# A change to a kernel

A Trainium2 kernel in raw Bass. Each change is traced through the code before it is run; then its result is given, and at the end why.

## The inputs

From the reference program:

~~~python
D_MODEL = 1024
BATCH = 1
SEQ = 512
DEPTH = 2
D_FF = 2816
MLSTM_HEADS = 4
MLSTM_HEAD_DIM = 64
MLSTM_WIDTH = MLSTM_HEADS * MLSTM_HEAD_DIM
MLSTM_CHUNK = 64
SSM_HEADS = 8
SSM_HEAD_DIM = 64
SSM_WIDTH = SSM_HEADS * SSM_HEAD_DIM
SSM_STATE = 128
SSM_GROUPS = 2
SSM_CONV = 4
SSM_CONV_DIM = SSM_WIDTH + 2 * SSM_GROUPS * SSM_STATE
SSM_CHUNK = 128
DIFF_HEADS = 4
DIFF_QK_DIM = 32
DIFF_V_DIM = 64
DIFF_WIDTH = DIFF_HEADS * DIFF_V_DIM
Q_BLOCK = 128
REL_BUCKETS = 32
REL_MAX_DIST = 128
D_MIX = MLSTM_WIDTH + SSM_WIDTH + DIFF_WIDTH
IN_SPLIT_SIZES = (MLSTM_WIDTH, MLSTM_WIDTH, MLSTM_WIDTH, MLSTM_WIDTH, MLSTM_HEADS, MLSTM_HEADS,
                  SSM_WIDTH, SSM_CONV_DIM, SSM_HEADS,
                  2 * DIFF_HEADS * DIFF_QK_DIM, 2 * DIFF_HEADS * DIFF_QK_DIM, DIFF_WIDTH)
D_IN = sum(IN_SPLIT_SIZES)
NORM_EPS = 1e-6
DEPTH_2 = 1
GRID_W = 64
CTX_LEN = 256
MIX_WIDTH = D_MODEL
DN_WIDTH = MIX_WIDTH // 2
DN_HEADS = 4
DN_HEAD_DIM = DN_WIDTH // DN_HEADS
def setup_inputs(seed=0):
    out = dict(first_inputs(seed))
    for name, value in second_inputs(seed + 1).items():
        if name != "x":
            out[name + "_2"] = value
    return out
def setup_inputs(seed=0):
    import zlib
    import numpy as np
    out = dict(_drawn_inputs(seed))
    spreads = {}
    factors = {'ssm_conv_b': 5.277,
     'ctx_2': 6.973,
     'c_ctx_2': 8.0,
     'b_mod_2': 8.0,
     'norm1_2': 8.0,
     'norm2_2': 8.0,
     'a_log_2': 3.73,
     'dn_norm_2': 8.0,
     'pool_scale_2': 4.297,
     'norm_f_2': 2.827}
    for name, (base, spread) in spreads.items():
        noise = np.random.default_rng([zlib.crc32(name.encode()), seed]).standard_normal(out[name].shape)
        drawn = base * np.exp(spread * noise) if base else spread * noise
        out[name] = __import__('jax').numpy.asarray(drawn.astype(out[name].dtype))
    for name, factor in factors.items():
        out[name] = (out[name] * factor).astype(out[name].dtype)
    return out
~~~

## The kernel

This version passes the check below. Parts that the changes do not touch are left out, as marked.

~~~python
import math
import numpy as np
import concourse.bass as bass
import concourse.mybir as mybir
from concourse.alu_op_type import AluOpType as ALU
F32 = mybir.dt.float32
FR = mybir.dt.float32r
U32 = mybir.dt.uint32
ACT = mybir.ActivationFunctionType
AX = mybir.AxisListType.X
T = 512
D = 1024
# ... lines 13 to 19 stand in the diff
SLOT = 2048
CONSTS = ["ident", "one", "b32", "GE", "GT", "LE", "LT", "NEGU", "I2"]
def const_arrays():
    p = np.arange(128)[:, None]
    j = np.arange(128)[None, :]
    c = {
        "ident": p == j, "one": np.ones((128, 128)), "b32": (p // 32 == j // 32) / 32.0,
        "GT": p > j, "LE": p <= j, "LT": p < j, "GE": p >= j,
        "NEGU": np.where(p <= j, 0.0, BIG), "I2": p % 64 == j % 64,
# ... lines 29 to 38 left out
    for g, w in enumerate((2, 4, 8, 16)):
# ... lines 40 to 58 left out
    out, at = {}, 0
# ... lines 60 to 63 left out
class Count:
    def __init__(self, nc, name, k):
        self.sem, self.n, self.value, self.k = nc.alloc_semaphore(name), 0, {}, k
    def tick(self, key, by=1):
        self.n += by
        assert self.value.setdefault(key, self.n) == self.n, key
        return self.sem, by
    def at(self, key):
        return self.sem, (self.value.get(key, 1) if self.k.counting else self.value[key])
# ... lines 73 to 75 left out
    def tick(self, key, by=1):
        return self.count.tick((self.name, key), by)
    def at(self, key):
        return self.count.at((self.name, key))
class Eng:
    def __init__(self, h):
        self.h, self.seen = h, {}
    def wait_ge(self, *points):
        for sem, v in points:
            if self.seen.get(sem.name, 0) < v:
                self.seen[sem.name] = v
                self.h.wait_ge(sem, v)
# ... lines 88 to 90 left out
class Ring:
    def __init__(self, k, name, slots, before=None):
        self.slots, self.count, self.released = slots, 0, {}
        self.landed = [k.count(f"{name}{i}") for i in range(len(slots))]
        self.before = before or {}
# ... lines 96 to 98 left out
    def place(self, n):
        return n % len(self.slots)
    def last(self, n):
        return n - len(self.slots)
    def free(self, e, n):
        i = self.place(n)
        if n >= len(self.slots):
            for c, key in self.released.get(self.last(n), ()):
                e.wait_ge(c.at(key))
        else:
            for c, key in self.before.get(i, ()):
                e.wait_ge(c.at(key))
    def load(self, e, n, src, w=SLOT):
        i = self.place(n)
        self.free(e, n)
        e.h.dma_start(self.slots[i][:, 0:w], src).then_inc(*self.landed[i].tick(n, 16))
    def at(self, n):
        return self.landed[self.place(n)].at(n)
    def slot(self, n, w=SLOT):
        return self.slots[self.place(n)][:, 0:w]
class Once(Ring):
    def __init__(self, k, name, slots, once, pairs):
        super().__init__(k, name, slots)
        self.both = {}
        self.wide = {a: k.at(k.where[slots[a][0].tensor.name] + slots[a][0].offset, 2 * SLOT) for a, b in pairs if self.joined(k, a, b)}
        self.turns = [i for p in pairs for i in p]
        assert sorted(self.turns + list(once)) == list(range(len(slots)))
    def joined(self, k, a, b):
        a, b = self.slots[a], self.slots[b]
        at = [k.where[x[0].tensor.name] + x[0].offset for x in (a, b)]
        return len(a) == len(b) == 1 and at[0] + SLOT == at[1]
    def place(self, n):
        m = n - len(self.slots)
        return n if m < 0 else self.turns[m % len(self.turns)]
    def last(self, n):
        m = n - len(self.slots)
        return self.turns[m] if m < len(self.turns) else n - len(self.turns)
    def load(self, e, n, src):
        i, c = self.place(n), 0
        self.free(e, n)
        for part in self.slots[i]:
            w = part.shape[1]
            e.h.dma_start(part, src[:, c:c + w]).then_inc(*self.landed[i].tick(n if c + w == SLOT else (n, c), 16))
            c += w
    def load_two(self, e, n, src):
        i = self.place(n)
        if n >= len(self.slots) and i in self.wide:
            self.free(e, n)
            self.free(e, n + 1)
            e.h.dma_start(self.wide[i], src).then_inc(*self.landed[i].tick(n, 16))
            self.both[n + 1] = n
        else:
            self.load(e, n, src[:, 0:SLOT])
            self.load(e, n + 1, src[:, SLOT:2 * SLOT])
    def at(self, n):
        n = self.both.get(n, n)
        return self.landed[self.place(n)].at(n)
    def chunk(self, n, c):
        if n >= len(self.slots):
            a = self.place(n & ~1)
            if a in self.wide:
                c += 4 * (n & 1)
                return self.wide[a][:, c * 512:c * 512 + 512]
        for part in self.slots[self.place(n)]:
# ... lines 163 to 187 left out
class Space:
    def __init__(self, *regions):
        self.regions, self.used = regions, [0] * len(regions)
    def get(self, n):
        n = (n + 7) // 8 * 8
        for i, r in enumerate(self.regions):
            if self.used[i] + n <= r.shape[1]:
                self.used[i] += n
                return r[:, self.used[i] - n:self.used[i]]
        raise MemoryError(n)
class Kernel:
# ... lines 199 to 205 stand in the diff
        self.ring = Ring(self, "w_landed", [al(SLOT) for _ in range(NSLOT)])
        self.kst = al(128 * len(CONSTS))
        self.K = {n: self.kst[:, i * 128:(i + 1) * 128] for i, n in enumerate(CONSTS)}
        self.CO = {n: i * 128 for i, n in enumerate(CONSTS)}
        self.sel = al(512)
        self.coff, cn = offsets(COLS)
        self.roff, rn = offsets(ROWS)
        self.cols, self.oms = al(cn), al(16)
        self.rowsf = al(max(rn, SLOT))
        self.rows = self.rowsf[:, 0:rn]
# ... lines 216 to 218 left out
        self.sw = v3(self.fr(al(1024)), 32)
        self.swh, self.swl = self.sw[:, :, 0:16], self.sw[:, :, 16:32]
        self.xT = v3(al(4096), 8)
        self.hTf = al(4096)
        self.hT = v3(self.hTf, 8)
        self.rstd = al(512)
        self.b4f = al(2048)
        self.bias4 = v3(self.b4f, 4)
        self.ctxS = v3(al(1024), 8)
        self.two = [al(512), al(512)]
# ... lines 229 to 234 stand in the diff
        self.hd = nc.dram_tensor("h_scratch", [T, D], F32)
        self.idd = nc.dram_tensor("idx_scratch", [1024], U32)
        self.vd = nc.dram_tensor("val_scratch", [1024], F32)
        self.Fd = nc.dram_tensor("F_scratch", [4, 128, 640], F32)
    def count(self, name):
        if name not in self.counts:
            self.counts[name] = Count(self.nc, name, self)
        return self.counts[name]
    def at(self, a, n, dt=F32):
        h = self.nc.alloc_sbuf_tensor_at(f"b{self.nbuf}", [128, n], dt, offset=MEM_AT + 4 * a)
        self.nbuf += 1
        self.where[h.name] = a
        return h[:, :]
    def al(self, n):
        if n >= 512:
# ... lines 250 to 256 stand in the diff
    def fr(self, ap):
        return self.at(self.where[ap.tensor.name] + ap.offset, ap.shape[1], FR)
    def parts(self, hi, lo, n=512):
        h, l = v3(self.fr(hi), 8), v3(self.fr(lo), 8)
        return lambda k: (h[:, k, 0:n], l[:, k, 0:n])
    def col(self, n, i=0, w=1):
        return self.cols[:, self.coff[n][0] + i:self.coff[n][0] + i + w]
    def row(self, n):
        return self.rows[:, self.roff[n][0]:self.roff[n][0] + self.roff[n][1]]
# ... lines 266 to 270 left out
class Stage:
    def __init__(self, k, kind, name):
        self.k, self.name = k, name
        self.P, self.S, self.V, self.G = (Part(k.count(f"{kind}_{n}"), name) for n in ("sums", "acts", "vecs", "pools"))
        self.ends = []
        self.two, self.nacc, self.rstd = k.two, k.nacc, k.rstd
        self.small_to = None
        self.lo = self.V
    def enter(self, e):
        for c, key in self.before.ends:
# ... lines 281 to 286 left out
    def __init__(self, kind, n, half, src, tag, nf=8):
        self.kind, self.n, self.half, self.src, self.tag, self.nf = kind, n, half, src, tag, nf
class Dense(Stage):
    after, presplit = None, False
# ... lines 291 to 294 left out
    def add(self, kind, src, w, tag, nf=8):
        n = self.k.ring.reserve(1)
        for half in range(2):
# ... lines 298 to 312 left out
    def load_sp(self, e, i):
        it = self.items[i]
        if it.half == 0:
            self.k.ring.load(e, it.n, *it.src)
    def views(self, i):
        it, u = self.items[i], (self.g0 + i) % 3
        slot = self.k.ring.slot(it.n, it.src[1])
# ... lines 320 to 328 left out
        it = self.items[i]
        return self.P.at(("sum", i + 1 if it.kind == "tok" and it.half == 0 else i))
    def split_act(self, e, i):
        hi, lo, src = self.views(i)
        e.wait_ge(self.k.ring.at(self.items[i].n))
# ... lines 334 to 339 left out
    def split_lo(self, e, i):
# ... lines 341 to 343 left out
        if self.items[i].half:
            self.k.ring.released[self.items[i].n] = [(self.lower(j), ("lo", j)) for j in (i - 1, i)]
# ... lines 346 to 360 left out
        half = self.items[i].half
# ... lines 362 to 407 left out
    def norm_act(self, e, bank, n):
        act(e, self.k.warm[:, 1:2], self.k.warm[:, 0:1], ACT.Sqrt)
        e.wait_ge(self.P.at("spread"))
        act(e, self.rstd[:, 0:n], bank[:, 0:n], ACT.Sqrt).then_inc(*self.S.tick("rstd"))
# ... lines 412 to 422 left out
    def scale_dve(self, e, n, src, dst, scale_col, shift_col=None, full=None, behind=()):
        r = self.rstd[:, 0:n]
        e.wait_ge(self.S.at("rstd"))
# ... lines 426 to 443 left out
    def small_pe(self, e, bank, w, n, src):
        W = self.k.sw[:, 8 * w:8 * w + 8, :]
# ... lines 446 to 469 left out
class Begin(Dense):
    def __init__(self, k):
        super().__init__(k, "begin", "start")
        self.items = []
        self.dma = {n: k.count(f"in_{n}") for n in ("cols", "k_const")}
        self.dx = [k.count(f"in_x{i}") for i in range(4)]
        self.ends = [(self.V, ("add", 7))]
# ... lines 477 to 480 left out
    def act(self, e):
        k, A, after = self.k, self.k.A, self.after
        e.h.dma_start(k.cols, A["cols"]).then_inc(*self.dma["cols"].tick(0, 16))
        for i in range(4):
            e.h.dma_start(k.xT[:, 2 * i:2 * i + 2, :], v3(A["xt"], 8)[:, 2 * i:2 * i + 2, :]).then_inc(*self.dx[i].tick(0, 16))
        e.h.dma_start(k.kst, A["k_const"]).then_inc(*self.dma["k_const"].tick(0, 16))
# ... lines 487 to 489 left out
        e.wait_ge(self.dma["cols"].at(0))
# ... lines 491 to 497 left out
    def dve(self, e):
        k, after = self.k, self.after
        e.h.memset(k.warm, 1.0).then_inc(*self.V.tick("warm"))
        after.split_dve(e, 0)
        e.wait_ge(self.dma["cols"].at(0))
# ... lines 503 to 509 left out
class Modulation(Stage):
    def __init__(self, k, host):
# ... lines 512 to 516 left out
        self.load = {}
        self.dma = {n: k.count(f"in_{n}") for n in ("k_oh", "rel_bias", "k_neg", "smallw", "rows", "F_out", "bias", "crow")}
        self.ends = [(self.V, "Ac"), (self.dma["F_out"], 0)]
    def consts(self, e):
        e.wait_ge(self.host.before.dma["k_const"].at(0), self.dma["rows"].at(0))
    def after_item(self, n):
        st = {5: [("begin", 0), ("small", 0)], 7: [("rel", 0)], 9: [("rel", 1), ("silu", 0)], 10: [("relout", 0)],
              72: [("MOD", 0)]}
        out = st.get(n, [])
        j, r = divmod(n - 11, 5)
        if 0 <= j < 12 and r < 4:
            if r % 2 == 0:
                self.load[2 * j + r // 2] = self.k.ring.reserve(1)
            out = out + [("mod", 4 * j + r)]
        return out
    def sp(self, e, name, i):
        k, A = self.k, self.k.A
        if name == "begin":
            for h in range(4):
                r = slice(32 * h, 32 * h + 32)
                e.h.dma_start(self.oh[r, :], A["k_oh"]).then_inc(*self.dma["k_oh"].tick(h - 3, 16))
                e.h.dma_start(self.rb[r, :], A["rel_bias"]).then_inc(*self.dma["rel_bias"].tick(h - 3, 16))
            e.h.dma_start(self.neg, A["k_neg"]).then_inc(*self.dma["k_neg"].tick(0, 16))
            e.h.dma_start(self.smw, A["smallw"]).then_inc(*self.dma["smallw"].tick(0, 16))
            e.h.dma_start(k.rows, A["rows"]).then_inc(*self.dma["rows"].tick(0, 16))
            e.h.dma_start(self.crow, A["crow"]).then_inc(*self.dma["crow"].tick(0, 16))
        elif name == "mod" and i % 2 == 0:
            self.k.ring.load(e, self.load[i // 2], self.k.A["wmod"][i // 2])
    def pe(self, e, name, i):
        k, B = self.k, self.k.bank
        if name == "rel":
            if i == 0:
                e.wait_ge(self.dma["k_oh"].at(0), self.dma["rel_bias"].at(0), self.host.S.at("rstd"))
# ... lines 550 to 558 left out
    def act(self, e, name, i):
        k, A = self.k, self.k.A
        if name == "small":
            e.wait_ge(self.dma["smallw"].at(0))
            e.h.copy(k.swh, v3(self.smw, 32)).then_inc(*self.S.tick("swh"))
        elif name == "silu":
            e.wait_ge(self.dma["crow"].at(0))
# ... lines 566 to 568 left out
    def dve(self, e, name, i):
# ... lines 570 to 579 left out
        elif name == "rel":
            c0, n = ((0, 512), (512, 128))[i]
            for h in range(4):
                e.wait_ge(self.P.at(("F", i, h)), self.dma["k_neg"].at(0))
# ... lines 584 to 588 left out
        elif name == "mod":
            n = self.load[i // 2]
            w = k.ring.slot(n)[:, 1024 * (i % 2):1024 * (i % 2) + 1024]
            e.wait_ge(k.ring.at(n), self.V.at("silu"))
# ... lines 593 to 598 left out
            if i % 2:
                k.ring.released[n] = [(self.V, ("mod", i, 1 if i < 16 else 0))]
# ... lines 601 to 610 left out
    def pool(self, e, name, i):
        k = self.k
        if name == "relout":
            e.wait_ge(self.V.at(("F", 1, 3)))
            e.h.dma_start(k.Fd.ap().rearrange("h p x -> p h x"), self.F).then_inc(*self.dma["F_out"].tick(0, 16))
            e.wait_ge(self.dma["F_out"].at(0))
            src = bass.AP(tensor=k.Fd, offset=127, ap=[[639, 128], [128 * 640, 4], [1, 512]])
            e.h.dma_start(k.bias4, src).then_inc(*self.dma["bias"].tick(0, 16))
# ... lines 619 to 685 left out
class Delta(Stage):
# ... lines 687 to 689 left out
    def __init__(self, k, name, nt, kT, Kt, Vt, qT, ab, O, groups, parts, al, host=None):
        super().__init__(k, "delta", name)
        self.ready, self.after = host is None, None
        self.nt, self.kT, self.Kt, self.Vt, self.qT, self.ab, self.O, self.host = nt, kT, Kt, Vt, qT, ab, O, host
        w8 = lambda: v3(k.al(8 * nt), nt)
        self.a, self.beta, self.x, self.e_, self.u, self.d = (w8() for _ in range(6))
        self.nb, self.eg, self.bt, self.tail, self.etot = (w8() for _ in range(5))
# ... lines 697 to 713 left out
        self.ends = [(self.V, (s, j, self.last)), (self.P, (s, j, "state")), (self.S, (s, j, "r")),
                     (self.G, (s, j, "mask"))]
# ... lines 716 to 754 left out
    def old(self, r, j):
# ... lines 756 to 759 left out
    def piece(self, step, j):
        return self.O[:, self.tile(step, j), (j % 4) * 128:(j % 4) * 128 + 128]
# ... lines 762 to 774 left out
    def half(self, j):
        return (0, 64) if j < 4 else (64, 0)
    def pe_step(self, e, name, r):
        k, P, S, V, G, K = self.k, self.P, self.S, self.V, self.G, self.k.K
# ... lines 779 to 781 left out
        if name == "cum":
            B = k.bank[7]
            if self.host:
                self.host.enter(e)
                e.wait_ge(self.host.S.at("rstd"))
# ... lines 787 to 795 left out
        for j in J if name not in self.SETUP else ():
            q = j % self.m
            B = self.B[q]
            if name == "ex":
                lam = K["LE"] if j < 4 else K["GE"]
                e.wait_ge((G if r and self.ready else V).at((s, j, "XB")))
                if r:
                    e.wait_ge(V.at((*self.old(r, j), "off")))
                else:
                    e.wait_ge(S.at("etot"))
                    if self.host is None and j < 4:
                        e.wait_ge(self.before.V.at(("pool", 3)), self.before.S.at(("mT", 3)))
                mm(e, B[:, 128:256], self.XB[q], lam).then_inc(*P.tick((s, j, "ex")))
            elif name == "kk":
                kh = self.kT[:, j % 4, self.cs(s, j)]
                e.wait_ge(S.at((s, j, "Ex")))
                if r:
                    e.wait_ge(V.at((*self.old(r, j), self.last)))
# ... lines 814 to 878 left out
        P, S, V = self.P, self.S, self.V
        R = (slice(0, 64), slice(64, 128))
        (L, M), (B, C) = ([x[j % self.m] for j in pair] for x in (self.LB, self.B))
        I, lo = self.AI[pair[0] % self.m // 2], 64 if lev < 4 else 128
# ... lines 883 to 899 left out
    def act_step(self, e, name, r):
        k, P, S, V = self.k, self.P, self.S, self.V
# ... lines 902 to 920 left out
        elif name == "cum":
            B = k.bank[7]
            e.wait_ge(P.at("cum"))
            act(e, self.eg, v3(B[:, 0:n8], nt), ACT.Exp).then_inc(*S.tick("eg"))
            act(e, self.tail, v3(B[:, n8:2 * n8], nt), ACT.Exp).then_inc(*S.tick("tail"))
            act(e, self.etot, v3(B[:, 2 * n8:3 * n8], nt), ACT.Exp).then_inc(*S.tick("etot"))
        for j in J if name not in self.SETUP else ():
# ... lines 928 to 932 left out
            elif name == "kk" and not self.ready:
# ... lines 934 to 936 left out
                if r:
                    e.wait_ge(P.at((*self.old(r, j), "state")))
# ... lines 939 to 963 left out
    def weights(self, e, r, j, part):
        K, s = self.k.K, self.rounds[r][0]
        if r:
            e.wait_ge(self.P.at((*self.old(r, j), "ex")))
        ts(e, self.XB[j % self.m], K["GT"] if j < 4 else K["LT"], self.sc(self.x, s, j), ALU.mult).then_inc(
            *part.tick((s, j, "XB")))
    def dve_step(self, e, name, r):
        k, P, S, V, G, K = self.k, self.P, self.S, self.V, self.G, self.k.K
# ... lines 972 to 1007 left out
        for j in J if name not in self.SETUP else ():
# ... lines 1009 to 1043 left out
            elif name == "Y" and not self.zero(s):
                e.wait_ge(P.at((s, j, "kS")))
                stt(e, self.R[q], B[:, 256:384], self.sc(self.eg, s, j), self.value(s, j), ALU.mult, ALU.subtract).then_inc(
                    *V.tick((s, j, "R")))
            elif name == "wu" and self.qT is not None:
                o = self.piece(s, j)
                e.wait_ge(S.at((s, j, "r")))
                stt(e, o, B[:, 384:512], self.sc(self.eg, s, j), o, ALU.mult, ALU.add).then_inc(*V.tick((s, j, "o1")))
# ... lines 1052 to 1064 left out
    def pool_step(self, e, name, r):
        k, S, G = self.k, self.S, self.G
# ... lines 1067 to 1086 left out
        elif name == "tr" and self.ready:
            h = self.HALVES[1]
            e.wait_ge(self.after.lower(r - 1).at(("lo", r - 1)) if r else self.after.G.at(("gate", 3)))
            for j in J:
                q = j % self.m
                e.wait_ge(self.V.at((s, j, "Q")))
                if r:
                    e.wait_ge(self.P.at((*self.old(r, j), "lev", 5)))
                tt(e, self.LB[q][h, 128:192], self.Q[q][h, h], k.K["I2"][h, 0:64], ALU.add).then_inc(*G.tick((s, j, "T", 0)))
        elif name == "lev0" and self.ready and self.kept(s):
            for j in J:
                q, c = j % self.m, slice((j % 4) * 128, (j % 4) * 128 + 128)
                K_ = self.Kt[:, self.tile(s, j), c]
                if r:
                    e.wait_ge(self.P.at((*self.old(r, j), "state")))
# ... lines 1102 to 1105 left out
class Context(Conv):
# ... lines 1107 to 1115 left out
        self.two, self.rstd = [al(256), al(256)], al(256)
# ... lines 1117 to 1121 left out
        self.dma = k.count("in_ctx")
        self.ends = [(self.V, "S0"), (self.S, ("turn", 3)), (self.P, ("turn", 3))]
# ... lines 1124 to 1148 left out
    def pe(self, e, name, i):
        k, P, S, V, B = self.k, self.P, self.S, self.V, self.k.bank
# ... lines 1151 to 1153 left out
        elif name == "small":
            e.wait_ge(self.host.S.at("rstd"))
# ... lines 1156 to 1176 left out
    def act(self, e, name, i):
        k, P, S, V, B = self.k, self.P, self.S, self.V, self.k.bank
        if name == "load":
            e.h.dma_start(self.cT, v3(k.A["ctxt"], 8)).then_inc(*self.dma.tick(0, 16))
# ... lines 1181 to 1196 left out
    def dve(self, e, name, i):
        k, P, S, V, B = self.k, self.P, self.S, self.V, self.k.bank
# ... lines 1199 to 1203 left out
        elif name == "scale":
            e.wait_ge(S.at("rstd"))
# ... lines 1206 to 1208 left out
            stt(e, t, self.cT[:, i, :], k.Ac[:, i:i + 1], self.rstd, ALU.mult, ALU.mult).then_inc(*V.tick(("unshifted", i)))
# ... lines 1210 to 1226 left out
class FFN(Dense):
# ... lines 1228 to 1254 left out
        self.ends = [(self.V, ("add", 7)), (self.P, ("sum", self.mine[-1]))]
# ... lines 1256 to 1269 left out
    def sp(self, e):
        for name, i in self.steps():
            if name == "sum":
                if i == 1 and self.before.name == "start":
                    e.wait_ge(self.before.dx[0].at(0))
# ... lines 1275 to 1309 left out
    def pre_act(self, e, k):
        e.wait_ge(self.before.x_there(k))
# ... lines 1312 to 1319 left out
    def pe(self, e):
        k, P, S, V = self.k, self.P, self.S, self.V
        for name, i in self.steps():
            if name == "guest":
                self.guest.pe(e, *i)
            elif name == "norm":
                if self.before.name == "start":
                    e.wait_ge(self.before.dma["k_const"].at(0))
                self.norm_pe(e, k.bank[7], 512, self.before.V.at(("add", 7)))
            elif name == "sum":
# ... lines 1330 to 1337 left out
                elif self.before.name[:3] == "ffn":
                    e.wait_ge(self.before.read(self.before.mine[n - 4]))
# ... lines 1340 to 1352 left out
        k, P, S, V = self.k, self.P, self.S, self.V
# ... lines 1354 to 1386 left out
    def dve(self, e):
        k, P, S, V = self.k, self.P, self.S, self.V
        self.enter(e)
        for name, i in self.steps():
# ... lines 1391 to 1403 left out
            elif name == "read" and tag[0] == "gate":
                f = tag[1]
                e.wait_ge(P.at(("sum", i)), S.at("rstd"))
                if f >= 2:
                    e.wait_ge(V.at(("silu", f - 2)))
                tt(e, self.g[f % 2], self.bank(i)[:, :], k.rstd, ALU.mult).then_inc(*V.tick(("g", f)))
            elif name == "read" and tag[0] == "up":
# ... lines 1411 to 1415 left out
                tt(e, t, t, k.rstd, ALU.mult).then_inc(*V.tick(("scaled", f)))
# ... lines 1417 to 1431 left out
class Mixer(Dense):
# ... lines 1433 to 1492 left out
        self.ends = [(self.V, ("add", 7)), (self.P, ("sum", len(self.items) - 1))]
# ... lines 1494 to 1506 left out
    def pre_act(self, e, c):
# ... lines 1508 to 1510 left out
        e.wait_ge(self.before.x_there(c))
# ... lines 1512 to 1525 left out
    def raw_read(self, e, i):
        e.wait_ge(self.P.at(("sum", i)), self.V.at("xzero"))
        tt(e, self.put(i), self.k.bank[self.bank(i)][:, :], self.k.rstd, ALU.mult).then_inc(*self.V.tick(("put", i, 0)))
# ... lines 1529 to 1568 left out
        for which, h in self.SSM.get(i, ()):
# ... lines 1570 to 1663 left out
        kind, blk, half = self.items[i].tag
# ... lines 1665 to 1691 left out
    def pe(self, e):
        k, P, S, V, G, K, B = self.k, self.P, self.S, self.V, self.G, self.k.K, self.k.bank
        for name, i in self.steps():
# ... lines 1695 to 1768 left out
            elif name == "mA":
                h, r0 = i, (i % 2) * 64
                qh, kh = self.qk[r0:r0 + 64, h // 2, :], self.qk[r0:r0 + 64, 2 + h // 2, :]
# ... lines 1772 to 1898 left out
    def wide(self, s):
# ... lines 1900 to 1905 left out
        half = self.items[i].half
# ... lines 1907 to 1921 left out
        k, P, S, V, B = self.k, self.P, self.S, self.V, self.k.bank
# ... lines 1923 to 1955 left out
        P, S, V, B = self.P, self.S, self.V, self.k.bank
# ... lines 1957 to 1974 left out
        P, S, V, B = self.P, self.S, self.V, self.k.bank
# ... lines 1976 to 1995 left out
    def act(self, e):
        k, P, S, V, G, B = self.k, self.P, self.S, self.V, self.G, self.k.bank
        self.enter(e)
        for name, i in self.steps():
# ... lines 2000 to 2148 left out
            elif name == "parts":
                e.wait_ge(P.at(("turn", {0: 1, 6: 7}.get(i, i))))
# ... lines 2151 to 2170 left out
    def dve(self, e):
        k, P, S, V, K, B, G = self.k, self.P, self.S, self.V, self.k.K, self.k.bank, self.G
        self.enter(e)
        for name, i in self.steps():
# ... lines 2175 to 2329 left out
            elif name == "sS":
                e.wait_ge(P.at(("sS", i)), S.at("wexp"))
                e.h.tensor_copy(self.St[:, 0, :], self.wide(0)).then_inc(*V.tick(("S", i, 1)))
                for t in (1, 2):
                    new, old = self.St[:, t, :], self.St[:, t - 1, :]
                    e.wait_ge(V.at(("S", i, t)))
                    tt(e, v3(new, 4), v3(old, 4), self.per_head(self.eT, t, i), ALU.mult).then_inc(*V.tick(("kept", i, t)))
                    e.wait_ge(V.at(("kept", i, t)))
                    tt(e, new, self.wide(t), new, ALU.add).then_inc(*V.tick(("S", i, t + 1)))
            elif name == "sI":
                e.wait_ge(P.at(("sI", i)), S.at("wexp"))
                for t in range(1, 4):
                    s = self.St[:, t - 1, :]
                    tt(e, v3(s, 4), v3(self.wide(t - 1), 4), self.per_head(self.eL, t, i), ALU.mult).then_inc(
# ... lines 2344 to 2375 left out
        V, S, l = self.V, self.S, self.l
# ... lines 2377 to 2383 left out
            e.h.tensor_reduce(ms, sq, AX, ALU.add).then_inc(*V.tick((which, "sum")))
# ... lines 2385 to 2399 left out
        k, V, G, S = self.k, self.V, self.G, self.S
# ... lines 2401 to 2458 left out
        k, S, V = self.k, self.S, self.V
# ... lines 2460 to 2467 left out
        S, V = self.S, self.V
# ... lines 2469 to 2472 left out
        k, P, S, V, B = self.k, self.P, self.S, self.V, self.k.bank
# ... lines 2474 to 2496 left out
class Mixer2(Conv):
# ... lines 2498 to 2504 left out
        self.gate, self.ab = v3(al(2048), 4), v3(al(64), 4)
# ... lines 2506 to 2508 left out
        self.utf, self.rawf = al(2048), al(2064)
# ... lines 2510 to 2520 left out
        self.dma, self.dma_inv = k.count("in_poolw"), k.count("in_inv")
# ... lines 2522 to 2530 left out
        self.ends = [(self.V, "O"), (self.S, ("mT", 3)), (self.P, ("pool", 3))]
# ... lines 2532 to 2541 left out
        for i, it in enumerate(self.items):
# ... lines 2543 to 2585 left out
        it = self.items[i]
        return self.P.at(("half", i + 1) if it.kind == "tok" and it.half == 0 else ("sum", i))
    def tok_pe(self, e, i, bank, src, ready):
        half = self.items[i].half
# ... lines 2590 to 2602 left out
        it = self.items[i]
        return 2 * it.tag[1] + it.half
    def tok_to(self, i):
        kind, blk, half = self.items[i].tag
# ... lines 2607 to 2611 left out
    def box_pe(self, e, g, bank, bx):
        wide = sorted(range(4), key=lambda t: self.reach(g, t).start - self.reach(g, t).stop)
        for part in (self.uhi4, self.ulo4):
            for t in wide:
                first = part is self.uhi4 and t == wide[0]
                c = slice(0, 512) if first else self.reach(g, t)
                p = mm(e, bank[:, c], part[:, t, g, :], bx[:, t, c], first, part is self.ulo4 and t == wide[3])
        return p
    def cut(self, i):
        _, blk, half = self.items[i].tag
        return slice(2 * half, 2 * half + 2), slice(2 * (blk % 2), 2 * (blk % 2) + 2)
    def box_act(self, e, g):
        e.wait_ge(self.k.ring.at(self.nbox + g))
        e.h.copy(self.bx[g], v3(self.k.ring.slot(self.nbox + g), 4)).then_inc(*self.S.tick(("bx", g)))
# ... lines 2626 to 2629 left out
    def pe(self, e):
        k, P, S, V, B = self.k, self.P, self.S, self.V, self.k.bank
        self.enter(e)
        for name, i in self.steps():
            if name == "norm":
                self.norm_pe(e, B[7], 512, self.before.V.at(("add", 7)))
            elif name == "sum" and i == 0:
                self.pair_pe(e)
            elif name == "sum" and i > 1:
# ... lines 2639 to 2644 left out
                else:
                    old = [j for j in range(i) if self.items[j].kind == "tok" and self.items[j].half == it.half]
                    if old:
                        e.wait_ge(V.at(("ulo", old[-1])) if self.items[old[-1]].tag[0] == "ut" else S.at(("tok", old[-1])))
# ... lines 2649 to 2661 left out
            elif name == "delta":
                e.wait_ge(V.at("small"))
                self.delta.pe_step(e, self.delta.SETUP[i], 0)
# ... lines 2665 to 2676 left out
            elif name == "box":
# ... lines 2678 to 2685 left out
                k.ring.released[n] = [(P, ("box", i))] + (self.delta.ends if i >= 2 else [])
            elif name == "pool":
                b = 2 * (i % 2) + 1
                e.wait_ge(S.at(("mT", i)), self.dma.at(0))
# ... lines 2690 to 2704 left out
    def act(self, e):
        k, P, S, V, B = self.k, self.P, self.S, self.V, self.k.bank
        self.enter(e)
        e.h.dma_start(self.poolw, k.A["poolw"]).then_inc(*self.dma.tick(0, 16))
        e.h.dma_start(k.b4f, k.A["k_inv"]).then_inc(*self.dma_inv.tick(0, 16))
        for name, i in self.steps():
# ... lines 2711 to 2718 left out
            elif name == "delta":
                self.delta.act_step(e, self.delta.SETUP[i], 0)
            elif name == "sum":
# ... lines 2722 to 2725 left out
                elif it.tag[0] == "gate":
# ... lines 2727 to 2738 left out
            elif name == "gate":
                e.wait_ge(S.at(("tok", self.last_gate - 1 + i // 2)), P.at("small_tr"))
                if i >= 2:
                    e.wait_ge(V.at(("gate", i - 2)))
                act(e, k.two[i % 2], self.gate[:, i, :], ACT.Tanh).then_inc(*S.tick(("gtanh", i)))
# ... lines 2744 to 2752 left out
    def dve(self, e):
        k, P, S, V, B = self.k, self.P, self.S, self.V, self.k.bank
# ... lines 2755 to 2757 left out
        for name, i in self.steps():
            if name == "split":
                self.split_dve(e, i)
            elif name == "norm":
                self.norm_dve(e, B[7], 512)
                self.split_dve(e, 2)
                e.wait_ge(S.at("rstd"))
                for c in range(9):
                    if c < 8:
                        if c > 1:
                            e.wait_ge(V.at(("h", c - 2)))
                        stt(e, k.two[c % 2], k.xT[:, c, :], k.A1[:, c:c + 1], k.rstd, ALU.mult, ALU.mult).then_inc(
# ... lines 2770 to 2779 left out
            elif name == "delta":
                e.wait_ge(V.at("small_tr"))
                self.delta.dve_step(e, self.delta.SETUP[i], 0)
# ... lines 2783 to 2789 left out
            elif name == "gate":
                t, g = k.two[i % 2], self.gate[:, i, :]
                e.wait_ge(S.at(("gtanh", i)))
                stt(e, g, t, 1.0, g, ALU.add, ALU.mult).then_inc(*V.tick(("gate", i)))
# ... lines 2794 to 2801 left out
            elif name == "O":
                e.wait_ge(P.at(("turn", 7)))
                e.h.memset(self.O.rearrange("p a b -> p (a b)"), 0.0).then_inc(*V.tick("O"))
                self.delta.dve_step(e, "first", 0)
# ... lines 2806 to 2811 left out
class MixerOut(Dense):
    def __init__(self, k, m, delta):
        super().__init__(k, "outb", "outb")
        self.m, self.nt, self.delta = m, 4, delta
        self.ms = k.oms
        at = k.where[m.O.tensor.name]
# ... lines 2818 to 2821 left out
        self.dma = k.count("in_router")
        tail = k.at(k.where[k.sw.tensor.name], 1024)
        cut = lambda a: [k.fr(a[:, 512 * i:512 * i + 512]) for i in range(a.shape[1] // 512)]
        self.ohi = (cut(k.hTf[:, 1024:2048]) + cut(k.hTf[:, 3072:4096]) + cut(k.hTf[:, 2048:3072]) +
                    cut(m.qkf[:, 2048:3072]))
        self.olo = cut(m.qkf[:, 0:2048]) + cut(k.hTf[:, 0:1024]) + cut(tail)
        self.units()
        self.items = []
        for blk in range(4):
            self.add("fm", k.A["wout2"][0, blk], SLOT, ("out", blk))
        self.number()
        self.ends = [(self.V, ("add", 7)), (self.P, ("sum", 7))]
# ... lines 2834 to 2841 left out
    def piece(self, c):
        return self.m.O[:, c // 4, 128 * (c % 4):128 * (c % 4) + 128]
    def final(self, c):
        t, h = c // 4, c % 4
        return self.delta.V.at((t, h, "out") if t >= 2 else (3 - t, 4 + h, "out"))
    def during(self, r, name):
        if r < 3:
            return {"ex": [("gate", 0)] if r == 0 else [], "wu": [("hi", r)], "state": [("lo", r)]}.get(name, [])
        return {"kk": [("square", 1)], "tr": [("square", 2)], "lev0": [("root", 1)], "lev5": [("scale", 1), ("pool", 0)],
                "Y": [("pool", 1)], "off": [("scale", 2)], "wu": [("pool", 2), ("pool", 3)]}.get(name, [])
# ... lines 2852 to 2874 left out
    def scale_piece(self, e, t):
        e.wait_ge(self.S.at(("root", 1 if t == 2 else t)), self.G.at(("gate", t)))
        for c in range(4 * t, 4 * t + 4):
            h = slice(128 * (c % 4), 128 * (c % 4) + 128)
            stt(e, self.piece(c), self.piece(c), self.ms[:, c:c + 1], self.m.gate[:, t, h], ALU.mult, ALU.mult).then_inc(
                *self.V.tick(("normed", c)))
    def early_act(self, e, name, i):
# ... lines 2882 to 2887 left out
        elif name == "pool":
            r = 2 if i < 2 else 3
            e.wait_ge(self.delta.P.at((r, self.delta.rounds[r][1][-1], "state" if i < 2 else "kS")))
# ... lines 2891 to 2896 left out
    def early_pool(self, e, name, i):
        if name == "gate":
            dn = v3(self.k.row("dn"), 1).to_broadcast([128, 4, 128])
            for t in range(4):
                g = v3(self.m.gate[:, t, :], 4)
                tt(e, g, g, dn, ALU.mult).then_inc(*self.G.tick(("gate", t)))
        elif name == "lo":
            self.split_pool(e, i)
        elif name == "pool":
            e.wait_ge(self.V.at(("normed", 11)), self.S.at(("yhi", 4 + i)))
            e.wait_ge(self.delta.G.at((3, self.delta.rounds[3][1][-1], "T", 0)))
# ... lines 2908 to 2919 left out
    def pe(self, e):
        k, P, S, V, B = self.k, self.P, self.S, self.V, self.k.bank
        for i in range(3):
            e.wait_ge(self.delta.V.at((3, 4 + i, "out")))
            if i == 2:
                self.enter(e)
                for c in range(4):
                    for t in range(4):
                        e.wait_ge(V.at(("normed", 4 * t + c)))
                        p = k.tr(e, B[c][:, t * 128:t * 128 + 128], self.m.O[:, t, c * 128:c * 128 + 128])
# ... lines 2930 to 2947 left out
    def act(self, e):
        k, P, S, V, B = self.k, self.P, self.S, self.V, self.k.bank
# ... lines 2950 to 2954 left out
        e.h.dma_start(self.wr, v3(k.A["smallw"][:, 384:512], 8)).then_inc(*self.dma.tick(0, 16))
# ... lines 2956 to 2967 left out
    def dve(self, e):
        k, P, S, V, B = self.k, self.P, self.S, self.V, self.k.bank
# ... lines 2970 to 2976 left out
        for i in range(8):
# ... lines 2978 to 2983 left out
            if i == 0:
                e.wait_ge(self.dma.at(0))
# ... lines 2986 to 2994 left out
class Experts(Dense):
    def __init__(self, k, m):
        super().__init__(k, "exp", "exp")
        al = k.al
        at = k.where[k.units.tensor.name]
        htf = k.at(at, 4096)
        self.ht, self.out = v3(htf, 4), v3(htf, 4)
# ... lines 3002 to 3008 left out
        assert k.top <= at + 6144
        k.reset(k.where[m.qkf.tensor.name])
        self.xe, self.xeT = al(1024), v3(al(1024), 8)
        later_a = al(2048)
        assert k.top <= k.where[m.gate.tensor.name]
        k.reset(k.where[m.gate.tensor.name])
        yef = al(2048)
        self.yhi, self.ylo = k.fr(yef[:, 0:1024]), k.fr(yef[:, 1024:2048])
        assert k.top <= k.where[m.O.tensor.name]
        k.reset(k.where[m.O.tensor.name])
        self.hid, self.hidT = al(1024), v3(al(1024), 8)
        later_b = al(2048)
        assert k.top <= k.where[m.utf.tensor.name]
        self.oh = [k.fr(x) for x in k.two]
        self.xt = [self.xe, later_a[:, 0:1024], later_b[:, 0:1024], later_b[:, 1024:2048]]
        self.rows = [later_a[:, 1024:1536], later_a[:, 1536:2048], k.two[0], self.iot]
        half = lambda a: [a[:, 0:SLOT], a[:, SLOT:2 * SLOT]]
# ... lines 3026 to 3064 stand in the diff
        for c in self.stored:
            e.wait_ge(c.at(0))
        yield
    def wide_pe(self, e, pr, m, bank, src, halves=(0, 1)):
        for kh in halves:
            n = 24 * pr + 4 * m + 2 * kh
            e.wait_ge(self.ring.at(n), self.ring.at(n + 1))
            for c in range(4):
                kk = kh * 4 + c
                for x in range(2):
                    p = mm(e, bank[64 * x:64 * x + 64, :], src[:, kk, 64 * x:64 * x + 64], self.ring.chunk(n + x, c), kk == 0, kk == 7)
            p.then_inc(*self.P.tick(("w", pr, m, kh)))
            for x in range(2):
                self.ring.released[n + x] = [(self.P, ("w", pr, m, kh))]
# ... lines 3079 to 3083 left out
    def xT_pe(self, e, pr):
        e.wait_ge(self.gat[pr].at(0))
# ... lines 3086 to 3090 left out
        P, V = self.P, self.V
# ... lines 3092 to 3119 left out
        S, V = self.S, self.V
# ... lines 3121 to 3132 left out
    def pe(self, e):
        k, P, S, V, B = self.k, self.P, self.S, self.V, self.k.bank
# ... lines 3135 to 3146 left out
        for src, rev, b, name in ((self.vals, self.rev[:, 64:128], 0, "vT"), (self.idxf, self.rev[:, 0:64], 2, "ixT")):
            e.wait_ge(S.at(("ht", 3)), V.at("idxf" if b else "rev"))
# ... lines 3149 to 3155 left out
        for pr in range(8):
# ... lines 3157 to 3191 left out
    def ht_pe(self, e, m):
        i, k0, x = m // 2, 4 * (m % 2), self.before
        if m >= 6:
            e.wait_ge(self.S.at(("ht", m - 6)))
        elif m > 2:
            e.wait_ge(self.V.at("logits"))
# ... lines 3198 to 3200 left out
        p.then_inc(*self.P.tick(("ht", m)))
    def act(self, e):
        k, P, S, V, B = self.k, self.P, self.S, self.V, self.k.bank
        self.enter(e)
        e.wait_ge(V.at("recip"))
        act(e, k.ms[:, 0:4], k.ms[:, 0:4], ACT.Sqrt).then_inc(*S.tick("rstd"))
# ... lines 3207 to 3209 left out
        for m in range(8):
            i, k0 = m // 2, 4 * (m % 2)
            e.wait_ge(P.at(("ht", m)), S.at("rstd"))
            act(e, self.ht[:, i, k0 * 128:k0 * 128 + 512], self.htbank(m)[:, :], ACT.Copy, scale=k.ms[:, i:i + 1]).then_inc(
                *S.tick(("ht", m)))
        for pr in range(8):
# ... lines 3216 to 3267 left out
        V = self.V
# ... lines 3269 to 3276 left out
        P, S, V, B = self.P, self.S, self.V, self.k.bank
# ... lines 3278 to 3305 left out
        P, V = self.P, self.V
# ... lines 3307 to 3320 left out
    def dve(self, e):
        k, P, S, V, B, lg, mx = self.k, self.P, self.S, self.V, self.k.bank, self.lg, self.mx
# ... lines 3323 to 3328 left out
        e.wait_ge(S.at("rstd"), self.before.P.at(("router", 7)), self.before.V.at("base"))
        for t in range(4):
            p = stt(e, lg[:, 2 * (t % 2) + t // 2, :], B[t][:, 0:16], r[:, t:t + 1], self.before.base, ALU.mult, ALU.add)
        p.then_inc(*V.tick("logits"))
        bc = mx.to_broadcast([128, 4, 16])
        e.wait_ge(V.at("logits"))
# ... lines 3335 to 3338 left out
        e.h.tensor_reduce(mx[:, :, 0], lg, AX, ALU.add).then_inc(*V.tick("sum"))
# ... lines 3340 to 3378 left out
        for pr in range(8):
# ... lines 3380 to 3401 left out
    def pool(self, e):
        k, P, V, G = self.k, self.P, self.V, self.G
# ... lines 3404 to 3410 left out
        e.wait_ge(self.dma["h"].at(3), V.at("ixT"))
        for pr in range(8):
            if pr:
                e.wait_ge(P.at(("xT", pr - 1, 1)))
            e.h.indirect_dma_start(self.xe, None, k.hd.ap(),
                                   bass.IndirectOffsetOnAxis(ap=self.ixT[:, pr:pr + 1], axis=0)).then_inc(
                *self.gat[pr].tick(0, 16))
        yield
def build(nc, A, out_x):
    k = Kernel(nc, A, out_x)
# ... lines 3421 to 3427 left out
    for s in stages:
        if s.name[:3] == "mix":
            s.bias_in = first.guest.dma["bias"]
    stages[2].raw_free = [(first.guest.dma["F_out"], 0)]
    stages[5].raw_free = stages[4].guest.ends
    m = Mixer2(k)
    n = k.ring.count
    space = Space(m.utf, m.rawf, *(k.ring.slots[i % 4] for i in (n + 2, n + 3)))
    stages += [m, Delta(k, "mixd", 4, m.kT, m.Kt, m.Vt, m.qT, m.ab, m.O, [(4, 5, 6, 7, 0, 1, 2, 3)], Space(k.hTf, k.b4f).get, space.get)]
    d = m.delta = stages[-1]
    d.qk = v4(m.qkf, 2, 4)
    d.after = MixerOut(k, m, d)
    stages += [d.after, Experts(k, m)]
    stages[-1].delta = d
    for a, b in zip(stages, stages[1:]):
        b.before = a
# ... lines 3444 to 3483 left out
def lay_out(i):
# ... lines 3485 to 3494 left out
    for j, (n, l) in enumerate(pairs):
# ... lines 3496 to 3509 left out
    for n, k in (("eg", "w_gate_2"), ("eu", "w_up_2"), ("ed", "w_down_2")):
# ... lines 3511 to 3540 left out
    rows["dtb2"] = f(i["dt_bias_2"])[0].reshape(8)
    rows["dn"] = f(i["dn_norm_2"])[0]
    o["cols"] = np.concatenate([cols[n] for n, _ in COLS], 1)
    o["rows"] = np.tile(np.concatenate([rows[n] for n, _ in ROWS])[None], (128, 1))
    o["rel_bias"] = f(i["rel_bias"])
    o["xt"] = k8(f(i["x"])[0].T)
    o["ctxt"] = k8(f(i["ctx_2"])[0].T)
    o["k_const"], o["k_oh"], o["k_neg"], o["k_box"], o["k_inv"] = const_arrays()
    return {n: np.ascontiguousarray(a) for n, a in o.items()}
# ... lines 3550 to 3556 stand in the diff
    out = nc.dram_tensor("out_x", (T, D), F32, kind="ExternalOutput").ap()
    build(nc, A, out)
    r = _run(nc, [arrays], core_ids=[0])
    return r.results[0]["out_x"].reshape(1, T, D)
~~~

## The check

Each version is built for the chip and then run in the instruction-level simulator with its race detector on. The run must end, and the outputs must be finite and agree with the reference within bounds. A version can fail by a data race, a semaphore race, a deadlock, NaN or inf, wrong values, a read of memory that it has not written, or a refusal by the build. The simulator fills memory that was never written with NaN and refuses most reads of bytes that still belong to an earlier tile. The race detector takes semaphore waits and drains, with what follows from them, as order. Queue order serves between TensorE's matmuls and transposes, except in the row-tile case below; on another engine it does not order a compute instruction's write after an earlier compute instruction's read, whatever the distance. It also counts as data races, when nothing orders them, two engines on one PSUM bank and 32-partition quadrant, reads included; two matmuls from different row tiles of one tiling mode into one bank and quadrant; and two Pool instructions in which different Q7 cores both read or both write the same 16 partitions, the cores being counted from each operand's start partition. A wait on an engine's compute instruction covers its earlier compute instructions. Most reads of SBUF or PSUM bytes last written under another tensor's name are refused, padding included.

## Change 1, to the kernel above

~~~diff
--- before.py
+++ after.py
@@ -13,7 +13,8 @@
 FF = 2816
 NF = FF // 128
 BIG = 1.0e30
-MEM_AT = 16512
+SCRATCH = 8192
+MEM_AT = SCRATCH + 128
 LINE = 64
 EPS = 1e-6
 NSLOT = 4
@@ -199,7 +200,7 @@
     def __init__(self, nc, A, out_x):
         self.nc, self.A, self.out_x, self.counting = nc, A, out_x, True
         self.counts, self.top, self.where, self.nbuf, self.unit_log = {}, 0, {}, 0, []
-        self.NM = 53000
+        self.NM = 53000 + SLOT
         self.memu = nc.alloc_sbuf_tensor_at("memu", [128, 192], U32, offset=MEM_AT + 4 * self.NM)
         self.bank = [nc.alloc_psum_tensor(f"ps{i}", [128, 512], F32) for i in range(8)]
         al = self.al
@@ -229,6 +230,7 @@
         self.nacc = self.rstd
         self.low = al(4096)
         self.units = al(3 * 2048)
+        self.early = self.at(self.NM - SLOT, SLOT)
         self.base = self.top
         self.w_hi, self.w_lo, self.w_used = self.count("w_hi"), self.count("w_lo"), self.count("w_used")
         self.dram = nc.dram_tensor
@@ -250,7 +252,7 @@
             self.top = (self.top + LINE - 1) // LINE * LINE
         a = self.top
         self.top += (n + 7) // 8 * 8
-        assert self.top <= self.NM, (self.top, self.NM)
+        assert self.top <= self.NM - SLOT, (self.top, self.NM)
         return self.at(a, n)
     def reset(self, to=None):
         self.top = self.base if to is None else to
@@ -3026,39 +3028,47 @@
         span = lambda a, n, skip=0: k.at(k.where[a.tensor.name] + skip, n)
         worn = span(m.poolw, SLOT)
         tables, states = span(k.kst, 1536, 256), span(k.ctxS, 1024)
-        self.slots = [[a] for a in (k.b4f, *half(k.low), m.utf, m.rawf[:, 0:SLOT], worn)] + [[tables, states[:, 512:1024]]] + [
-            [a] for a in (k.rowsf[:, 0:SLOT], yef, *k.ring.slots, *half(k.hTf), later_a, later_b, *half(htf))] + [
-            [span(k.sw, 1024), k.rstd, states[:, 0:512]]]
+        inner = span(m.O, SLOT)
+        self.slots = [[a] for a in (*half(k.low), m.utf, m.rawf[:, 0:SLOT])] + [
+            [tables, states[:, 512:1024]], [k.rowsf[:, 0:SLOT]], [inner], [span(k.sw, 1024), k.rstd, states[:, 0:512]]] + [
+            [a] for a in (*k.ring.slots, k.b4f, worn, *half(k.hTf), yef, later_a, *half(htf), later_b, k.early)]
         self.idx, self.ixT = k.memu[:, 0:64], k.memu[:, 64:72]
         self.dma = {n: k.count(f"d_{n}") for n in ("h",)}
         self.gat = [k.count(f"gather{i}") for i in range(8)]
-        self.ring = Once(k, "e_landed", self.slots, (8, 15, 16, 19),
-                         ((0, 5), (1, 2), (3, 4), (6, 7), (9, 10), (11, 12), (13, 14), (17, 18)))
-        assert sorted(self.ring.wide) == [1, 3, 9, 11, 13, 17]
+        self.ring = Once(k, "e_landed", self.slots, (6, 7, 16, 17, 20, 21),
+                         ((0, 1), (2, 3), (4, 5), (8, 9), (10, 11), (12, 13), (14, 15), (18, 19)))
+        assert sorted(self.ring.wide) == [0, 2, 8, 10, 14, 18]
         self.stored = [k.count(f"out_x{i}") for i in range(4)]
-    def wides(self):
-        return [("eg", 0), ("eu", 0), ("eg", 1), ("eu", 1), ("ed", 0), ("ed", 1)]
+    def weights(self, n):
+        pr, m, kh = n // 24, n % 24 // 4, n % 4 // 2
+        w, half = [("eg", 0), ("eu", 0), ("eg", 1), ("eu", 1), ("ed", 0), ("ed", 1)][m]
+        return self.k.A[w][4 * pr + 2 * half + kh]
+    def load_first(self, e, n):
+        x = n % 2
+        self.ring.load(e, n, self.weights(n)[:, x * SLOT:x * SLOT + SLOT])
     def sp(self, e):
         k = self.k
-        for i in range(7):
-            self.ring.before[i] = self.delta.ends
-        self.ring.before[7] = [(self.before.G, ("gate", 3))]
-        self.ring.before[8] = [(self.before.V, ("normed", 15))]
+        before, S = self.ring.before, self.S
+        for i in (0, 1, 2, 3, 4, 12, 13):
+            before[i] = self.delta.ends
+        before[5] = [(self.before.G, ("gate", 3))]
+        before[16] = [(self.before.V, ("normed", 15))]
         for i in range(4):
             old = [n for n in range(k.ring.count - 4, k.ring.count) if n % 4 == i][0]
-            self.ring.before[9 + i] = k.ring.released.get(old, ())
-        self.ring.before[13] = self.ring.before[14] = self.ring.before[15] = [(self.before.P, ("sum", 7))]
-        self.ring.before[16] = [(self.P, ("ht", 7))]
-        self.ring.before[17] = self.ring.before[18] = self.ring.before[19] = [(self.gat[0], 0)]
-        for pr in range(8):
-            for m, (w, half) in enumerate(self.wides()):
-                for kh in range(2):
-                    if (pr, m, kh) == (0, 4, 0):
-                        for i in range(4):
-                            e.wait_ge(self.S.at(("ht", 2 * i + 1)))
-                            e.h.dma_start(k.hd.ap()[i * 128:i * 128 + 128, :], self.ht[:, i, :]).then_inc(
-                                *self.dma["h"].tick(i, 16))
-                    self.ring.load_two(e, 24 * pr + 4 * m + 2 * kh, k.A[w][4 * pr + 2 * half + kh])
+            before[8 + i] = k.ring.released.get(old, ())
+        before[14] = before[15] = before[17] = [(self.before.P, ("sum", 7))]
+        before[7] = [(self.V, "logits")]
+        before[6] = before[20] = [(self.P, ("ht", 7))]
+        before[18] = before[19] = [(self.dma["h"], 3)]
+        for n in (21, 0, 1, 2, 3, 4, 5, 12, 13, 16, 8, 9, 10, 11, 14, 15, 17, 7):
+            self.load_first(e, n)
+        for i in range(4):
+            e.wait_ge(S.at(("ht", 2 * i + 1)))
+            e.h.dma_start(k.hd.ap()[i * 128:i * 128 + 128, :], self.ht[:, i, :]).then_inc(*self.dma["h"].tick(i, 16))
+        for n in (20, 6, 18, 19):
+            self.load_first(e, n)
+        for n in range(len(self.slots), 192, 2):
+            self.ring.load_two(e, n, self.weights(n))
         for i in range(4):
             e.wait_ge(self.S.at(("out", i)), self.V.at(("out", i)))
             e.h.dma_start(k.out_x[i * 128:(i + 1) * 128, :], self.out[:, i, :]).then_inc(*self.stored[i].tick(0, 16))
@@ -3550,7 +3560,7 @@
 def kernel(**inputs):
     import concourse.bacc as _bacc
     from concourse.bass_utils import run_bass_kernel_spmd as _run
-    nc = _bacc.Bacc("TRN2", target_bir_lowering=False, num_devices=1)
+    nc = _bacc.Bacc("TRN2", target_bir_lowering=False, num_devices=1, dynamic_dma_scratch_size=SCRATCH)
     arrays = {"in_" + n: a for n, a in lay_out(inputs).items()}
     A = {n[3:]: nc.dram_tensor(n, a.shape, mybir.dt.from_np(a.dtype), kind="ExternalInput").ap()
          for n, a in arrays.items()}
~~~

### Trace

1. The diff, in order.
- `SCRATCH = 8192`, `MEM_AT = SCRATCH + 128`: the base of all SBUF tensors drops from 16512 to 8320 bytes.
- `self.NM = 53000 + SLOT`: the limit and the place of `memu` become 55048 words.
- `self.early`: 2048 words at word 53000.
- The `al` assert now stops at `NM - SLOT`.
- `Experts`: 22 slots instead of 20, reordered, with `inner` (over `m.O`) and `k.early` new; new once and pair lists.
- `weights`, `load_first` and a new `sp` order; the waits of slots 7, 18 and 19 are altered.
- `Bacc(...)` gets `dynamic_dma_scratch_size=SCRATCH`.

2. Space in bytes. `memu` starts at 8320 + 4*55048 = 228512. It was 16512 + 4*53000 = 228512, the same address. Its 192 words end at 229280, and the Trainium skill's SBUF page gives 224 KiB = 229376 per partition, so it fits. `early` covers words 53000 to 55048 and ends where `memu` begins. `al` refuses a top above 53000, so no `al` buffer reaches into it.

3. Is 8192 bytes of scratch enough for the Pool DMAs? The SBUF page identifies the carveout as the SWDGE descriptor ring. The printed Pool DMAs are `F_out` (128 by 4 rows), `bias` (the same count) and gathers of 128 rows. At 16 bytes a descriptor, 512 descriptors are 8192 bytes even if they all sat on one partition, and the page on DMA spreads them over 16 engines. Each gather after the first waits for `P.at(("xT", pr - 1, 1))`, so they do not pile up. The builder's exact limit is not printed, so a small doubt stays.

4. Slot numbers. `low` halves are 0 and 1; `utf` 2; `rawf` 3; `[tables, states 512:1024]` 4; `rowsf` 5; `inner` 6; `[sw, rstd, states 0:512]` 7; `k.ring.slots` 8 to 11; `b4f` 12; `worn` 13; `hTf` 14 and 15; `yef` 16; `later_a` 17; `htf` 18 and 19; `later_b` 20; `early` 21. Turns 0 to 5, 8 to 15, 18 and 19 make 16, and with six once slots all 22 are covered, so the assert holds. Part widths are 1536+512 for slot 4 and 1024+512+512 for slot 7, each 2048.

5. Joined pairs. Under the old numbers, `low`, `utf`/`rawf`, both ring pairs, `hTf` and `htf` were wide; `b4f`/`worn` was not. The new numbers are 0, 2, 8, 10, 14, 18, as asserted. Slot 4 has two parts, so (4,5) is not joined.

6. The ring by hand. n=22: m=0, place 0, `last` is `turns[0]` = 0; n=23 gives 1 and 1. n=26 uses slots 4 and 5; n=28 gives 8 and 9; n=36 gives 18 and 19. n=38: m=16, place 0, `last` = 22. n=190 is the last trip: m=168, 168 % 16 = 8, slots 10 and 11, `last` = 174. The length 22 is even, so `n & ~1` in `chunk` finds the first of each pair, and `both` maps the odd one.

7. Do the weights match? `weights(21)`: pr 0, m=5, kh=0, so `ed`, half 1, index 2. The old call at 24*0+4*5+0 = 20 loaded that array with 21 as its second half, and `x = 1` takes that half. n=190: pr 7, m=5, kh=1, index 28+2+1 = 31. `load_first` runs over 18 and then 4 numbers, and each of 0 to 21 occurs once.

8. Semaphores. Each slot keeps its own `landed` count. Slot 4 ticks 32 for n=4 and reaches 64 at n=26; that load waits for the PE's release of n=4, which follows the PE's wait. `dma["h"]` is shared by four DMAs, but it is awaited only at 64, their full total.

9. Can SP block for ever? The first 18 loads, apart from n=21, which waits on nothing, wait on delta and `MixerOut` events, and n=7 on `V "logits"`, which waits for `S "rstd"`, `router` and `base`; none of these needs an expert load. The h stores wait for `ht`. n=20 and n=6 wait for `("ht", 7)`, which PE issues before its first `wide_pe`. n=18 and 19 wait for the h stores just issued. No printed wait closes a cycle.

10. Carried waits. `low`, `utf`, `rawf`, tables, `b4f` and `worn` keep `delta.ends`; `rowsf` keeps `("gate", 3)`; `yef` keeps `("normed", 15)`; the ring slots keep their releases; `hTf` and `later_a` keep `("sum", 7)`; `later_b` keeps `("ht", 7)`.

11. Slots 18 and 19: the wait on gather 0 becomes `dma["h"]` at 64. The writes by ACT into `ht` precede the stores through `S.at(("ht", 2 * i + 1))`, and at 64 the stores have read every row. The only printed reader of `ht` is that store, so the replacement orders the bytes.

12. Slot 7 goes from gather 0 to `V "logits"`. Once `sw` is filled, its readers are the small products and `olo` through `tail`, all PE work; `logits` waits for `router` 7. `k.rstd` serves as `nacc`; the root in `k.ms` feeds `S "rstd"`, which `logits` also awaits. Could the top-k between `logits` and `ixT` use `rstd` or `ctxS` as scratch? Those lines are left out; no printed line does so.

13. Slot 6. `inner` is `m.O`, 2048 words. `MixerOut` transposes O on PE after `normed`, and `("ht", 7)` comes later on PE in program order, so the readers on PE are covered; the scaling and squaring lie upstream of `normed`. The load is ordered behind them.

14. The same 2048 words are `hid` and `hidT`: `k.reset(k.where[m.O.tensor.name])`, then two `al(1024)`. n=6 is pair 0, m=1, kh=1, the second K half of `eu` 0. Is `hid` written before PE has read n=6? The product of gate and up needs `("w", 0, 1, 1)`, whose increment sits on the matmuls that read n=6 and n=7; a write behind that is safe. `hidT` comes from transposes of `hid`, later still. An activated gate put into `hid` straight after m=0 would race; the writing lines are left out. The placement at the last block before the product fits a first write after m=1.

15. Later deadlines. `yef` at n=16 is read in m=4, kh=0; `yhi` needs the down product, complete at `("w", 0, 4, 1)`, so it comes after. `later_a` moves from n=15 to 17 and `later_b` from 16 to 20; `xt[1:]` and the first two of `rows` live there, and no printed line writes them during pair 0. `early` is written by its DMA under its own name and read only through the ring, behind `ring.at(21)`.

16. Weighing. Arithmetic, indices, semaphores and space close on printed lines. The riskiest new access is the load of n=6 into `m.O`; its past side is closed by `before[6] = before[20] = [(self.P, ("ht", 7))]`, and its future side rests on `hid` being written behind `("w", 0, 1, 1)`. Next is the earlier load of slot 7. The forecast is a pass; should it fail, a data race on `hid` or on slot 7 is the likeliest form.

Verdict before the run: it passes the check (chance of passing: 69 in 100).

### Result

The version passed the check. It also gave the right result on a Trainium2 chip.

## Why change 1 passed

A near version failed with a semaphore race:

~~~text
SemaphoreRace: SP (I-1108) waits for semaphore $161 d_h >= 16, which can be met by SP (I-1096) (incremented it to 16) and also by SP (I-1102) (incremented it to 64): on hardware the wait may pass after either.
~~~

From that version to this one:

~~~diff
--- before.py
+++ after.py
@@ -3060,5 +3060,5 @@
         before[7] = [(self.V, "logits")]
         before[6] = before[20] = [(self.P, ("ht", 7))]
-        before[18] = before[19] = [(self.dma["h"], i) for i in range(4)]
+        before[18] = before[19] = [(self.dma["h"], 3)]
         for n in (21, 0, 1, 2, 3, 4, 5, 12, 13, 16, 8, 9, 10, 11, 14, 15, 17, 7):
             self.load_first(e, n)
~~~

Four stores count on one semaphore: `*self.dma["h"].tick(i, 16)` for i = 0 to 3, reaching 16, 32, 48 and 64. Slots 18 and 19 are halves of the `htf` bytes that those stores read, so between them their loads must follow all four. `before[18] = before[19] = [(self.dma["h"], 3)]` waits for 64, the full total, which cannot be reached while any store is incomplete.

The near version listed `(self.dma["h"], i) for i in range(4)`, so `Ring.free` made SP wait for 16, 32 and 48 before 64. The stores were already issued and may complete together. The message names the wait `d_h >= 16`, which can be met by I-1096 (to 16) and also by I-1102 (to 64). I-1096 is likely the first store and I-1102 the last.

The deciding rule is that a wait must not be one that an increment it did not count can meet, unless that increment is ordered after the wait or after the increments that the wait counted; the message reports such a wait. The Trainium skill's DMA page adds that with several DMAs on one semaphore a partial count does not show which has landed. The near version also waited for 64, so its loads were likely still ordered; no run of it on a chip is shown.

The trace in hindsight. The forecast was right. Step 8 decided it: four increments of 16, "awaited only at 64, their full total"; the gather's `self.dma["h"].at(3)` is the same 64. Step 11 adds why the replaced wait protects slots 18 and 19.

Steps 9 and 13 rest partly on left-out PE lines for the place of `("ht", 7)`. Step 14 guesses where `hid` is first written, step 12 what scratch the top-k uses, and step 3 how much descriptor space the builder needs. The run settles these for this version: it built, no race was reported, and the chip's result was right. Step 16 ranked `hid` and slot 7 as riskiest; the near version broke at the `d_h` wait instead.

To carry over. When a change makes loads wait directly on a semaphore shared by several DMAs already in flight and not ordered among themselves, check that every wait asks for the full total of those issued. A wait on an intermediate count can then be met by more than one increment.
